# A change to a kernel

A Trainium2 kernel in raw Bass. Each change is traced through the code before it is run; then its result is given, and at the end why.

## The inputs

From the reference program:

~~~python
D_MODEL = 1024
BATCH = 1
SEQ = 256
DEPTH = 2
N_MIXERS = 2
Q_BLOCK = 128
ROPE_THETA = 10000.0
NORM_EPS = 1e-6
DIFF_HEAD_DIM = 64
DIFF_HEADS = D_MODEL // (2 * DIFF_HEAD_DIM)
DIFF_QK_WIDTH = DIFF_HEADS * 2 * DIFF_HEAD_DIM
DIFF_V_DIM = 2 * DIFF_HEAD_DIM
DIFF_V_WIDTH = DIFF_HEADS * DIFF_V_DIM
MLA_NOPE = 128
MLA_ROPE = 64
MLA_QK_DIM = MLA_NOPE + MLA_ROPE
MLA_V = 128
MLA_HEADS = D_MODEL // MLA_V
MLA_Q_LORA = 3 * D_MODEL // 8
MLA_KV_LORA = D_MODEL // 4
MLA_A_WIDTH = MLA_Q_LORA + MLA_KV_LORA + MLA_ROPE
N_GROUPS = 8
EXPERTS_PER_GROUP = 8
N_EXPERTS = N_GROUPS * EXPERTS_PER_GROUP
TOP_K = 2
EXPERT_FF = D_MODEL // 4
DEPTH_2 = 1
HEAD_DIM = 64
N_HEADS_SWA = D_MODEL // (2 * HEAD_DIM)
N_KV_SWA = max(1, N_HEADS_SWA // 4)
N_HEADS_FOX = D_MODEL // (2 * HEAD_DIM)
WINDOW = 128
BLOCK = 128
D_FF = ((8 * D_MODEL // 3 + 127) // 128) * 128
CONV_WIDTH = 3
EPS = 1e-6
NEG = -1e30
Q_A = N_HEADS_SWA * HEAD_DIM
KV_A = N_KV_SWA * HEAD_DIM
F_B = N_HEADS_FOX
def setup_inputs(seed=0):
    out = dict(first_inputs(seed))
    for name, value in second_inputs(seed + 1).items():
        if name != "x":
            out[name + "_2"] = value
    return out
def setup_inputs(seed=0):
    import zlib
    import numpy as np
    out = dict(_drawn_inputs(seed))
    spreads = {}
    factors = {'diff_lambda_k2': 4.106,
     'mla_q_a_norm': 5.603,
     'mla_kv_a_norm': 2.992,
     'mla_q_norm': 7.694,
     'mla_k_norm': 5.313,
     'moe_b_group': 3.882,
     'moe_b_expert': 3.93,
     'b_ada_2': 3.371,
     'g_attn_2': 7.717,
     'b_f_2': 3.42,
     'sinks_2': 170.309,
     'g_mlp_2': 4.803,
     'conv_b_2': 8.0}
    for name, (base, spread) in spreads.items():
        noise = np.random.default_rng([zlib.crc32(name.encode()), seed]).standard_normal(out[name].shape)
        drawn = base * np.exp(spread * noise) if base else spread * noise
        out[name] = __import__('jax').numpy.asarray(drawn.astype(out[name].dtype))
    for name, factor in factors.items():
        out[name] = (out[name] * factor).astype(out[name].dtype)
    return out
~~~

## The kernel

This version passes the check below. Parts that the changes do not touch are left out, as marked.

~~~python
import math
from contextlib import ExitStack
import numpy as np
import concourse.bass as bass
from concourse import mybir
ALU = mybir.AluOpType
ACT = mybir.ActivationFunctionType
F32 = mybir.dt.float32
I32 = mybir.dt.int32
AX = mybir.AxisListType.X
P = 128
S = 256
TT = S // P
D = 1024
DC = D // P
# ... lines 16 to 18 left out
NB = 512
RING = 12
# ... lines 21 to 27 left out
EXTRA = 4
# ... lines 29 to 33 left out
ROT = 64
MLA_Q, MLA_KV, MLA_QK, NOPE = 384, 256, 192, 128
# ... lines 36 to 39 left out
SPAN = 3 * P
# ... lines 41 to 69 left out
    diagonal, earlier = np.where(k <= q, q - k, FAR), np.where(q + P - k < WINDOW, q + P - k, FAR)
    dist = np.concatenate([diagonal, earlier, diagonal], 1)
    before = (np.arange(P)[:, None] < np.arange(P)[None, :]).astype(np.float32)
# ... lines 73 to 75 left out
KEPT = dict(ident=P, before=P, ones=P, rope=2 * TT * ROT, causal=SPAN)
LATER = dict(upto=P, dist=SPAN, experts=2 * P + 4 * E + 8)
def build(nc, t, out):
    with ExitStack() as ctx:
# ... lines 80 to 86 left out
        def sem(name):
            return Signal(ctx.enter_context(nc.semaphore(name)))
        counted_up = {}
        def shared(kind, total):
# ... lines 91 to 93 left out
            counted_up[kind][1] += total
# ... lines 95 to 97 left out
        hT = sb("hT", [P, DC, S])
# ... lines 99 to 102 left out
        pT = sb("pT", [P, 2 * SPAN])
# ... lines 104 to 109 left out
        ident, ones, before = at["ident"], at["ones"], at["before"]
        later = {}
        for name, width in LATER.items():
            later[name] = t["constants"][:, offset:offset + width]
# ... lines 114 to 134 left out
        eb = pT[:, 0:2 * FF].rearrange("p (b n) -> p b n", b=2)
        modrow = sb("modrow", [P, NB])
# ... lines 137 to 139 left out
        bank = [ctx.enter_context(nc.psum_tensor(f"bank{i}", [P, NB], F32)) for i in range(8)]
        mod_dram = nc.dram_tensor("mod_scratch", (6 * D,), F32, kind="Internal").ap()
        loaded = sem("loaded")
        unit_full = [sem(f"unit_full{i}") for i in range(RING + EXTRA)]
        unit_done = sem("unit_done")
        dve_step, pool_step = sem("dve_step"), sem("pool_step")
# ... lines 146 to 153 left out
        units = []
        cursor, filled, held = [0], [0] * (RING + EXTRA), [None] * (RING + EXTRA)
        def take(s, view=None, src=None):
            filled[s] += 1
            units.append((view, src, s, filled[s], held[s]))
            held[s] = len(units) - 1
            return held[s]
        def plan(view, src):
            cursor[0] += 1
            return take((cursor[0] - 1) % RING, view, src)
        def plan_experts():
            base = len(units)
# ... lines 166 to 169 left out
        def slot(u):
            s = units[u][2]
            return ring[:, s, :] if s < RING else BC[:, (s - RING) * UNIT:(s - RING + 1) * UNIT]
        def load_unit(sp, u):
            view, src, s, nth, earlier = units[u]
            if earlier is not None:
                sp.wait_ge(*unit_done(earlier + 1))
            sp.dma_start(view(slot(u)), src).then_inc(unit_full[s].sem, 16)
        def unit_here(pe, u):
            pe.wait_ge(*unit_full[units[u][2]](16 * units[u][3]))
        class Stage:
            tensor = vector = scalar = gpsimd = sync = staticmethod(lambda eng: None)
        def norm_stage(tile_ready, gain, shift=None, extra=(), late_root=False):
# ... lines 183 to 202 left out
            def turn(pe, tt):
                if late_root:
                    tile_ready(pe, tt)
                else:
                    pe.wait_ge(*scaled(tt + 1))
                rows = X if late_root else hn
                for c in range(DC):
                    i = nc.tensor.transpose(bank[4 + 2 * tt + c // 4][:, (c % 4) * P:(c % 4 + 1) * P],
                                            rows[:, tt, c:D:DC], ident)
                i.then_inc(turned.sem, 1)
            def evac(eng, tt, scalar):
# ... lines 214 to 216 left out
                for k in range(4):
                    c = k + 4 * scalar
                    dst, ps = hT[:, c, tt * P:(tt + 1) * P], bank[4 + 2 * tt + scalar][:, k * P:(k + 1) * P]
# ... lines 220 to 226 left out
                i.then_inc((out_a if scalar else out_v).sem, 1)
            def tile(pe, tt):
                pe.wait_ge(*out_v(tt + 1))
                pe.wait_ge(*out_a(tt + 1))
            def have_root(eng):
                eng.wait_ge(*rooted(TT))
# ... lines 233 to 244 stand in the diff
            products.product(pe, 1)
        def close_vector(dve, products, norm, first_added=True):
            if not first_added:
                products.add(dve, 0, 0)
            products.add(dve, 0, 1)
            norm.scale(dve, 0)
            products.add(dve, 1, 0)
            norm.evac(dve, 0, 0)
            products.add(dve, 1, 1)
            norm.scale(dve, 1)
            norm.evac(dve, 1, 0)
        def close_scalar(act, norm):
            for tt in range(TT):
                norm.square(act, tt)
                norm.evac(act, tt, 1)
        def close_vector_late(dve, products, norm, first_added=True):
# ... lines 261 to 264 left out
            norm.evac(dve, 0, 0)
            products.add(dve, 1, 1)
            norm.evac(dve, 1, 0)
        def close_tensor_short(pe, products, norm):
# ... lines 269 to 271 left out
            norm.turn(pe, 0)
        class OutStage:
            def __init__(self, blocks, add_to, heads_norm=None, gain=None):
                self.blocks, self.add_to, self.heads_norm, self.gain = blocks, add_to, heads_norm, gain
# ... lines 276 to 280 left out
            def turn_heads(self, pe, tt, g, heads_ready):
                heads_ready(pe, tt, g)
                for k in range(4):
                    c = 4 * g + k
                    i = nc.tensor.transpose(self.turn_bank(tt, g)[:, k * P:(k + 1) * P], hn[:, tt, c * P:(c + 1) * P], ident)
                i.then_inc(self.turned.sem, 1)
            def evac_heads(self, eng, tt, g):
                eng.wait_ge(*self.turned(2 * tt + g + 1))
                dst = hT[:, 4 * g:4 * g + 4, tt * P:(tt + 1) * P]
# ... lines 290 to 301 left out
            def pieces(self, pe, first, last):
                for k in range(first, last):
# ... lines 304 to 307 left out
                    u, view = self.blocks[n][1][g][0:2]
                    unit_here(pe, u)
                    i = nc.tensor.matmul(bank[2 + n][:, :], hT[:, c, 0:P], view(slot(u))[:, c % 4, :], start=(c == 0),
# ... lines 311 to 313 left out
            def product(self, pe, n):
                for u, view, cn, _ in self.blocks[n][1]:
                    unit_here(pe, u)
                    g = self.blocks[n][1].index((u, view, cn, False))
                    for c in range(4 * g, 4 * g + 4):
                        self.heads_in(pe, 1, c)
                        i = nc.tensor.matmul(bank[n][:, :], hT[:, c, P:S], view(slot(u))[:, c % 4, :], start=(c == 0),
                                             stop=(c == DC - 1))
                    i.then_inc(unit_done.sem, 1)
            def add(self, dve, tt, n):
                if tt == 0:
                    dve.wait_ge(*self.summed(n + 1))
                else:
                    dve.wait_ge(*unit_done(self.blocks[n][1][-1][0] + 1))
                self.add_to(tt, n, bank[2 * (1 - tt) + n][:, :]).then_inc(self.added.sem, 1)
            def ready(self, eng, tt):
                eng.wait_ge(*self.added(2 * (tt + 1)))
# ... lines 331 to 360 left out
                        self.heads_norm(dve, 0, 1)
                if i == (HEADS + 2 if self.heads_norm else HEADS):
                    self.evac_heads(dve, 0, 1)
                if i == 2 * HEADS - 1:
                    self.add(dve, 0, 0)
            def vector_end(self, dve):
# ... lines 367 to 373 stand in the diff
                return bank[sbanks[2 * (n % 2) + tt]]
            def last_unit(n):
                return blocks[n][1][-1][0]
            def tensor(pe):
                for n, (w, parts) in enumerate(blocks):
                    if n >= 2:
                        pe.wait_ge(*copied(2 * (n - 1)))
                    total = sum(p[2] for p in parts)
                    for tiles in ([(0,), (1,)] if n == 0 else [(0, 1)]):
                        if n == 0:
# ... lines 384 to 392 stand in the diff
                            if tiles[-1] == 1:
                                i.then_inc((unit_done if not keep else kept[0]).sem, 1)
            kept = [sem(name + "_kept")] if any(p[3] for b in blocks for p in b[1]) else [None]
            kept_of = {}
            count = 0
            for n, (w, parts) in enumerate(blocks):
                if parts[-1][3]:
                    count += 1
                    kept_of[n] = count
            def block_ready(eng, n):
                if n in kept_of:
                    eng.wait_ge(*kept[0](kept_of[n]))
                else:
                    eng.wait_ge(*unit_done(last_unit(n) + 1))
            def drain(eng):
                for n, (w, parts) in enumerate(blocks):
                    block_ready(eng, n)
                    for tt in range(TT):
                        evac(eng, n, tt, ps(n, tt)[:, 0:w]).then_inc(copied.sem, 1)
                    if fold:
                        fold(eng, n)
            st.tensor, st.drain, st.copied = tensor, drain, copied
            return st
        def square_units(w, ncols, order="(p c)", kc=DC, per=4, col0=0, nb=NB):
            src = w.rearrange("(p c) n -> p c n", c=kc) if order == "(p c)" else w.rearrange("(c p) n -> p c n", p=P)
            blocks = []
            for n0 in range(0, ncols, nb):
                wd = min(nb, ncols - n0)
                parts = []
                for c0 in range(0, kc, per):
                    cn = min(per, kc - c0)
                    def view(a, wd=wd, cn=cn):
                        return a[:, 0:cn * wd].rearrange("p (c n) -> p c n", c=cn)
                    u = plan(view, src[:, c0:c0 + cn, col0 + n0:col0 + n0 + wd])
                    parts.append((u, view, cn, False))
                blocks.append((wd, parts))
            return blocks
        def turn_stage(name, ready, jobs, scalar_only=False, fill_ready=None, bank0=4):
# ... lines 431 to 437 left out
            def tensor(pe):
                ready(pe)
                for f, fill in enumerate(fills):
# ... lines 441 to 444 left out
                    for k, (src, w, dst, scale) in enumerate(fill):
                        for tt in range(TT):
                            i = nc.tensor.transpose(bank[bank0 + f % 2][0:w, k * S + tt * P:k * S + (tt + 1) * P],
                                                    src(tt), ident)
                    i.then_inc(turned.sem, 1)
            def evac(eng, scalar):
                for f, fill in enumerate(fills):
# ... lines 452 to 454 left out
                    for k, (src, w, dst, scale) in enumerate(fill):
                        ps = bank[bank0 + f % 2][0:w, k * S:(k + 1) * S]
# ... lines 457 to 465 left out
            def vector(dve):
                evac(dve, False)
            def scalar(act):
                evac(act, True)
# ... lines 470 to 472 left out
            st.tensor, st.vector, st.scalar, st.ready = tensor, vector, scalar, done
            return st
        SC = BC[:, 8192:8192 + 6 * S].rearrange("p (b m s) -> p b m s", b=3, m=2)
        def attention_stage(name, ready, heads, scale, bias, out, filler=None, mix=False, sink=0, squares=None,
                            turned_in=pT, heads_ready=None, beside=None):
# ... lines 478 to 495 left out
            def tensor(pe):
                ready(pe)
# ... lines 498 to 509 left out
                def turn(i):
                    tt, h, w = place(i)
                    pe.wait_ge(*(mixed if mix else exped)(i + 1))
                    if i >= 1:
                        pe.wait_ge(*copied(i))
                    for m in range(outs):
                        for j in range(tt + 1):
                            x = nc.tensor.transpose(turn_bank[:, m * w + j * P:m * w + (j + 1) * P],
                                                    SC[:, i % 3, m, j * P:(j + 1) * P], ident)
                    x.then_inc(turned.sem, 1)
# ... lines 520 to 537 left out
                for i in range(items):
                    if i + ahead < items:
                        score(i + ahead)
                    turn(i)
# ... lines 542 to 652 left out
            st.tensor, st.vector, st.scalar, st.ready, st.masked = tensor, vector, scalar, done, masked
            return st
        n_loaded = [0]
        def start_sync(sp):
            def ld(dst, src, signal=loaded):
                sp.dma_start(dst, src).then_inc(signal.sem, 16)
# ... lines 659 to 669 stand in the diff
            ld(gains[:, 1, :, :], t["ffn_norm"].rearrange("l (p c) -> p l c", c=DC))
            ld(konst[:, P:], t["constants"][:, P:sum(KEPT.values())])
            ld(BC[:, 384:384 + ROT], t["diff_q_norm"][0].partition_broadcast(P))
            ld(BC[:, 448:448 + ROT], t["diff_k_norm"][0].partition_broadcast(P))
            for k, name in enumerate(("q1", "k1", "q2", "k2")):
                ld(BC[:, k * ROT:(k + 1) * ROT], t["diff_lambda_" + name][0].partition_broadcast(P))
            ld(ccol, t["c_2"].rearrange("a (p c) -> p (a c)", c=DC))
            ld(subln, t["diff_subln"].rearrange("a p -> p a"))
            ld(sinks, t["sinks_2"].partition_broadcast(P))
            ld(qk_gain[:, 0, :], t["mla_q_norm"][0].partition_broadcast(P))
            ld(qk_gain[:, 1, :], t["mla_k_norm"][0].partition_broadcast(P))
            ld(mla_gain[:, 0:3], t["mla_q_a_norm"].rearrange("a (p c) -> p (a c)", c=3))
            ld(mla_gain[:, 3:5], t["mla_kv_a_norm"].rearrange("a (p c) -> p (a c)", c=2))
            ld(mla_gain[:, 5:6], t["mla_q_norm"][0:1, 0:NOPE].rearrange("a p -> p a"))
            ld(mla_gain[:, 6:7], t["mla_k_norm"][0:1, 0:NOPE].rearrange("a p -> p a"))
            for layer in range(2):
                ld(router_b[:, layer, 0:GROUPS], t["moe_b_group"][layer].partition_broadcast(P))
                ld(router_b[:, layer, GROUPS:], t["moe_b_expert"][layer].partition_broadcast(P))
            ld(gains2[:, 0, :], t["g_attn_2"].rearrange("(p c) -> p c", c=DC))
            ld(gains2[:, 1, :], t["g_mlp_2"].rearrange("(p c) -> p c", c=DC))
            ld(f_bias, t["b_f_2"].partition_broadcast(P))
            assert n_loaded[0] == N_SMALL
        N_SMALL = 16 * 24
# ... lines 693 to 699 stand in the diff
        lam_exp = sem("lam_exp")
        lam_dot = sem("lam_dot")
        def have_small(eng):
            eng.wait_ge(*loaded(N_SMALL))
        n1 = norm_stage(lambda eng, tt: eng.wait_ge(*x_in[tt](16 * (2 - tt))), gains[:, 0, 0, :], extra=[(first, N_FIRST)],
                        late_root=True)
# ... lines 706 to 737 left out
        def copy_qkv(eng, n, tt, ps):
            n1.have_root(eng)
            return nc.scalar.activation(qkv[:, tt, n * NB:(n + 1) * NB], ps, ACT.Copy, scale=n1.rstd[:, tt:tt + 1])
# ... lines 741 to 743 left out
        def square_qk(act, n):
            if n >= 4:
                return
            for tt in range(TT):
                j = 2 * n + tt
                act.wait_ge(*p1.copied(j + 1))
# ... lines 750 to 757 stand in the diff
            sn1 = gtab[:, qk, 1, tt, 32:64].unsqueeze(1).broadcast_to([P, n_groups, 32])
            nc.vector.tensor_tensor(t1, x, cs, ALU.mult)
            nc.vector.tensor_tensor(t2[:, :, 0:32], x[:, :, 32:64], sn0, ALU.mult)
            dv.done(nc.vector.tensor_tensor(t2[:, :, 32:64], x[:, :, 0:32], sn1, ALU.mult))
            dv.done(nc.vector.tensor_tensor(t1, t1, t2, ALU.add))
        p1_qk = sem("p1_qk")
        def rope_vector(dve):
            for n in range(4):
                for tt in range(TT):
                    j = 2 * n + tt
                    x = qkv[:, tt, n * NB:(n + 1) * NB].rearrange("p (g d) -> p g d", d=ROT)
# ... lines 769 to 772 left out
                    t1 = rot1[:, 0, :].rearrange("p (g d) -> p g d", d=ROT)
                    t2 = rot1[:, 1, :].rearrange("p (g d) -> p g d", d=ROT)
                    rotate(dve, x, None, ROT, 8, n // 2, tt, t1, t2)
                    dve.wait_ge(*p1_rs(j + 1))
                    r = stat[:, 80 + 8 * (j % 2):88 + 8 * (j % 2)].unsqueeze(2).broadcast_to([P, 8, ROT])
                    dv.done(nc.vector.tensor_tensor(x, t1, r, ALU.mult))
# ... lines 779 to 785 left out
        qkT = BC[:, 0:8192].rearrange("p (j s) -> p j s", s=S)
# ... lines 787 to 792 left out
        t1 = turn_stage("t1", t1_ready, jobs)
        class Conditioning:
            def __init__(self, g0, g1, heads, at_bank):
                self.bank = bank[at_bank]
                w = t["w_ada_2"].rearrange("(p c) n -> p c n", c=DC)
                total = g1 - g0
                self.jobs = [[] for _ in range(heads)]
                self.copied = shared("mod_copied", total)
                self.stored = shared("mod_stored", 16 * total)
                self.total, self.g0 = total, g0
                for k in range(total * DC):
                    g, c = g0 + k // DC, k % DC
                    u = plan(lambda a: a, w[:, c, g * UNIT:(g + 1) * UNIT])
                    self.jobs[k * heads // (total * DC)].append((g, c, u))
            def tensor(self, pe, h):
                for g, c, u in self.jobs[h]:
                    if c == 0 and g > self.g0:
                        pe.wait_ge(*self.copied(g - self.g0))
                    unit_here(pe, u)
                    for q in range(4):
                        i = nc.tensor.matmul(self.bank[32 * q:32 * q + 32, :], cond_c[:, c:c + 1].broadcast_to([P, 32]),
                                             slot(u)[:, q * NB:(q + 1) * NB], start=(c == 0), stop=(c == DC - 1))
                    i.then_inc(unit_done.sem, 1)
            def scalar(self, act, h):
                for g, c, u in self.jobs[h]:
# ... lines 818 to 820 left out
                    act.wait_ge(*unit_done(u + 1))
# ... lines 822 to 827 left out
            def bank_read(self, eng):
                eng.wait_ge(*self.copied(self.total))
            def ready(self, eng):
                eng.wait_ge(*self.stored(16 * self.total))
# ... lines 832 to 839 left out
        def a1_ready(pe):
            t1.ready(pe)
            pe.wait_ge(*set_up(1))
            pe.wait_ge(*p1.copied(12))
# ... lines 844 to 863 left out
        def add_x(tt, n, ps):
            xs = X[:, tt, n * NB:(n + 1) * NB]
            return nc.vector.tensor_tensor(xs, xs, ps, ALU.add)
        def hT_lhs(c, tt):
            return hT[:, c, tt * P:(tt + 1) * P]
        o1 = OutStage(square_units(t["diff_w_out"][0], D, order="(c p)"), add_x, sub_norm, subln)
# ... lines 870 to 872 left out
        def moe(layer, name, x_ready, x_free, filler, after_norm=None):
            st = Stage()
            nrm = norm_stage(x_ready, gains[:, 1, layer, :], late_root=True)
            st.norm = nrm
# ... lines 877 to 919 left out
            xg = hT[:, :, :].rearrange("p c s -> p (c s)")[:, 0:DC * P].rearrange("p (c n) -> p c n", c=DC)
# ... lines 921 to 925 left out
            f_share_at, f_rows_at = BC[0:CAP, 6144:6144 + S], BC[0:CAP, 6400:6400 + D]
            f_share_2, f_table = BC[0:CAP, 7424:7424 + S], BC[:, 7680:7680 + 2 * TT * E]
            top = w[:, 48:50]
            equal, seen, e_logits = (w[:, a:a + 16].rearrange("p (t e) -> p t e", t=TT) for a in (0, 16, 32))
# ... lines 930 to 956 left out
            def tensor(pe):
# ... lines 958 to 1022 left out
                def block(b, m, kind, following, i=None):
                    n, u0 = kind.experts, base + m
                    def here(u):
                        s, nth = units[u][2:4]
                        pe.wait_ge(*unit_full[s](16 * nth if i is None else i * (16 * LOOPED) + 16 * nth))
                    tokens_in(b)
                    g = gate_up(kind.cap, [[slot(u0 + part * n + q) for q in range(n)] for part in range(2)])
                    for part in range(2):
                        for q in range(n):
                            here(u0 + part * n + q)
                        next(g).then_inc(unit_done.sem, n)
# ... lines 1034 to 1055 left out
                    next(g).then_inc(unit_done.sem, n)
# ... lines 1057 to 1112 left out
            def vector(dve):
# ... lines 1114 to 1220 left out
                def block(b, m, kind, following, i=None):
# ... lines 1222 to 1251 left out
                    nc.vector.tensor_copy(yrow[:, 0:NB], SIDE[0][:, :]).then_inc(rows_v.sem, 1)
# ... lines 1253 to 1256 left out
                over = dve.value_load(over_i[0:1, 0:1], min_val=0, max_val=S)
                with dve.If(over > 0):
# ... lines 1259 to 1266 left out
                    wait(nc.vector.scalar_tensor_tensor(out=f_col, in0=expert_no.unsqueeze(1).broadcast_to([P, TT, E]),
                                                        scalar=float(S), in1=excess, op0=ALU.mult, op1=ALU.add))
# ... lines 1269 to 1278 left out
                    with dve.Fori(0, E) as e:
                        with dve.Fori(0, WINDOWS) as k:
# ... lines 1281 to 1296 left out
                            nc.vector.tensor_copy(f_rows_at[:, 0:NB], SIDE[0][0:CAP, :])
                            nc.vector.tensor_copy(f_rows_at[:, NB:D], SIDE[1][0:CAP, :]).then_inc(f_rows.sem, 1)
            def scalar(act):
# ... lines 1300 to 1316 left out
                def block(b, m, kind, following, i=None):
# ... lines 1318 to 1326 left out
                    nc.scalar.activation(yrow[:, NB:D], SIDE[1][:, :], ACT.Copy).then_inc(rows_a.sem, 1)
# ... lines 1328 to 1333 left out
                over = act.value_load(over_i[0:1, 0:1], min_val=0, max_val=S)
# ... lines 1335 to 1340 left out
            def sync(sp):
                def load(m, w, expert, i=None):
                    u = base + m
                    s, earlier = units[u][2], units[u][4]
                    if m < RING or i is not None or m >= RING + EXTRA:
                        sp.wait_ge(*unit_done(earlier + 1 if i is None else i * (12 * PER) + (earlier + 1)))
                    expert_src = w[bass.ds(expert, 1), :, :].rearrange("e (p c) n -> p (e c n)", p=P)
                    sp.dma_start(slot(u), expert_src).then_inc(unit_full[s].sem, 16)
# ... lines 1349 to 1353 left out
                def ordered_block(m, kind, place, i=None):
                    load_block(m, kind, [sp.value_load(order_i[0:1, bass.ds(place + q, 1)] if i is not None else
                                                       order_i[0:1, place + q:place + q + 1], min_val=0, max_val=E - 1)
                                         for q in range(kind.experts)], i=i)
                x_free(sp)
# ... lines 1359 to 1361 left out
                sp.wait_ge(*ordered(1))
                ordered_block(18, PAIR, 0)
                with sp.Fori(0, LOOPED) as i:
# ... lines 1365 to 1368 left out
            def gpsimd(pool):
# ... lines 1370 to 1380 left out
                over = pool.value_load(over_i[0:1, 0:1], min_val=0, max_val=S)
# ... lines 1382 to 1391 left out
            st.product, st.add, st.ready = product, add, tile_done
            return st
        cond2 = Conditioning(1, 2, 8, 1)
        m1_base = len(units)
        m1 = moe(0, "m1", o1.ready, a1.ready, cond2)
        m1_units = (m1_base, m1_base + 3 * E)
        n2 = norm_stage(m1.ready, gains[:, 0, 1, :], late_root=True)
        A_WIDTH = MLA_Q + MLA_KV + ROT
        def copy_a(eng, n, tt, ps):
            n2.have_root(eng)
            return nc.scalar.activation(hn[:, tt, n * NB:n * NB + ps.shape[1]], ps, ACT.Copy, scale=n2.rstd[:, tt:tt + 1])
        pe_zeroed = sem("pe_zeroed")
        a_sq, a_rs = shared("sum_sq", 4), shared("sum_rs", 2)
        a_parts = [(0, MLA_Q), (MLA_Q, MLA_Q + MLA_KV)]
        def latent_scalar(act, k):
            a, b = a_parts[k]
            act.wait_ge(*pa.copied(2 * k + 2))
# ... lines 1409 to 1415 stand in the diff
                pool.wait_ge(*a_sq(2 * k + 2))
                r = stat[:, 448 + 2 * k:450 + 2 * k]
                po.done(nc.gpsimd.tensor_scalar(r, stat[:, 64 + 2 * k:66 + 2 * k], 1.0 / (b - a), EPS, ALU.mult, ALU.add))
                nc.gpsimd.tensor_tensor(r, r, half[:, 0:TT], ALU.pow).then_inc(a_rs.sem, 1)
        cT = BC[:, 8192:8192 + 5 * S].rearrange("p (c s) -> p c s", c=5)
        t3 = turn_stage("t3", lambda pe: pe.wait_ge(*pa.copied(2)),
# ... lines 1422 to 1424 left out
                        fill_ready=lambda pe, f: pe.wait_ge(*pa.copied(2 if f == 0 else 4)))
# ... lines 1426 to 1438 left out
        pq = project_stage("pq", lambda pe, tt: t3.ready(pe), lambda c, tt: cT[:, c, tt * P:(tt + 1) * P],
                           square_units(t["mla_w_qb"][0], 1536, kc=3, per=3, nb=2 * MLA_QK), copy_q,
# ... lines 1441 to 1443 left out
        for n in range(2):
            u = plan(lambda a: a.rearrange("p (c n) -> p c n", c=2), kv_src[:, :, n * 1024:(n + 1) * 1024])
            for hf in range(2):
                kv_blocks.append((NB, [(u, lambda a, hf=hf: a.rearrange("p (c n) -> p c n", c=2)[:, :, hf * NB:(hf + 1) * NB],
# ... lines 1448 to 1455 left out
        l_spare = (hn[:, :, :].rearrange("p t d -> p (t d)"), hT[:, :, :].rearrange("p c s -> p (c s)"))
# ... lines 1457 to 1466 left out
        pkv = project_stage("pkv", q_left, lambda c, tt: cT[:, 3 + c, tt * P:(tt + 1) * P], kv_blocks, copy_kv,
# ... lines 1468 to 1475 left out
        def heads_vector(dve):
            for tt in range(TT):
                nc.vector.tensor_copy(k_l[:, tt, :, NOPE:], hn[:, tt, MLA_Q + MLA_KV:A_WIDTH].unsqueeze(1)
# ... lines 1479 to 1499 left out
        nopeT = BC[:, 0:16 * S].rearrange("p (h k s) -> p h k s", h=HEADS, k=2)
        peT = BC[:, 16 * S:32 * S].rearrange("p (h k s) -> p h k s", h=HEADS, k=2)
# ... lines 1502 to 1509 left out
        def rotary_zero_gpsimd(pool):
            m1.ready(pool, 1)
            pool.wait_ge(*n2.rooted(TT))
            nc.gpsimd.memset(BC[ROT:P, 16 * S:32 * S], 0.0).then_inc(pe_zeroed.sem, 1)
        def l_turned(pe):
            pe.wait_ge(*pe_zeroed(1))
            t4q.ready(pe)
            t4k.ready(pe)
# ... lines 1518 to 1521 left out
        o2 = OutStage(square_units(t["mla_w_out"][0], D, order="(c p)"), add_x)
        a2 = attention_stage("a2", l_turned, [latent_head(h) for h in range(HEADS)], MLA_QK ** -0.5, causal_bias, o2)
        cond3 = Conditioning(2, 3, 8, 1)
        m2_base = len(units)
        m2 = moe(1, "m2", o2.ready, a2.ready, cond3, lambda pool: conditioning_gpsimd(pool))
# ... lines 1527 to 1530 left out
        def conditioning_gpsimd(pool):
            cond3.ready(pool)
# ... lines 1533 to 1545 left out
        n3 = norm_stage(m2.ready, modc[:, 1, :], shift=modc[:, 0, :], extra=[(mod_ready, 1)])
        z = A[:, 0:TT * HYB_IN].rearrange("p (t n) -> p t n", t=TT)
        QA, KA, VA, QB, KB, VB, FB = 0, 512, 640, 768, 1280, 1792, 2304
        in_src = t["w_in_2"].rearrange("(p c) n -> p c n", c=DC)
        def wide_unit(a):
            return a.rearrange("p (c n) -> p c n", c=DC)
        def z_unit(col):
            return plan(wide_unit, in_src[:, :, col:col + 2 * P])
        z_blocks = square_units(t["w_in_2"], 264, col0=VB + 2 * P)
        z_blocks.append((2 * P, [(z_unit(VB), wide_unit, DC, False)]))
        kv_unit = z_unit(KA)
        z_blocks.append((P, [(kv_unit, lambda a: wide_unit(a)[:, :, P:], DC, True)]))
# ... lines 1558 to 1564 stand in the diff
        z_out_v, z_out_a = sem("z_out_v"), sem("z_out_a")
        def z_left(eng, f):
            eng.wait_ge(*(z_out_a if f % 2 else z_out_v)(f // 2 + 1))
        def channel_bank(f):
            return bank[(2, 3, 0, 1, 2, 3, 2)[f]]
        def channel_block(pe, f, b):
            u = turned_units[f]
            unit_here(pe, u)
            w = wide_unit(slot(u))
            for c in range(DC):
                i = nc.tensor.matmul(channel_bank(f)[:, b * S:(b + 1) * S], w[:, c, b * P:(b + 1) * P],
                                     hT[:, c, :], start=(c == 0), stop=(c == DC - 1))
            if f == 0 or b == 1:
                i.then_inc(unit_done.sem, 1)
        def channels_tensor(pe):
            for f in range(5):
                if f < 4:
                    pe.wait_ge(*pz.copied(4 if f < 2 else 6))
# ... lines 1583 to 1607 left out
        def channels_evac(eng, f):
            eng.wait_ge(*unit_done(turned_units[f] + 1))
            ps = channel_bank(f)
            copy = (lambda dst, src: nc.scalar.activation(dst, src, ACT.Copy)) if f % 2 else nc.vector.tensor_copy
            pairs = ps[:, :].rearrange("p (j s) -> p j s", j=2)
            if f == 0:
                for kv in range(2):
                    for side in range(2):
                        i = copy(kT[side * ROT:(side + 1) * ROT, kv, :], ps[kv * ROT:(kv + 1) * ROT, 0:S])
# ... lines 1617 to 1623 left out
        fk = A[:, 5520:5520 + HEADS * S].rearrange("p (h s) -> p h s", h=HEADS)
# ... lines 1625 to 1630 left out
        fT = A[0:HEADS, 7568:7568 + S]
        def tables_gpsimd(pool):
            m2.ready(pool, 1)
            pool.wait_ge(*n3.rooted(TT))
            pool.dma_start(upto, later["upto"]).then_inc(table3.sem, 16)
            pool.dma_start(dist, later["dist"]).then_inc(table3.sem, 16)
        def forget_vector(dve):
            dve.wait_ge(*pz.copied(2))
# ... lines 1639 to 1653 left out
            nc.vector.tensor_copy(fT, bank[7][0:HEADS, 0:S]).then_inc(fx_rows.sem, 1)
# ... lines 1655 to 1671 left out
        def forget_turn(pe):
            pe.wait_ge(*fx_col(1))
            for tt in range(TT):
                i = nc.tensor.transpose(bank[7][0:HEADS, tt * P:(tt + 1) * P], f_sum[:, tt, :], ident)
            i.then_inc(fx_turned.sem, 1)
        def forget_spread(pe):
            pe.wait_ge(*fx_rows(1))
            for h in range(HEADS):
                i = nc.tensor.matmul(bank[4 + h // 2][:, (h % 2) * S:(h % 2 + 1) * S],
                                     ident[0:HEADS, h:h + 1].broadcast_to([HEADS, P]), fT, start=True, stop=True)
                if h % 2:
                    i.then_inc(fx_spread.sem, 1)
        def z_ready(pe):
            pe.wait_ge(*pz.copied(6))
# ... lines 1686 to 1699 left out
        pT3 = BC[:, 14 * S:20 * S]
        hbias = BC[:, 20 * S:24 * S].rearrange("p (b m s) -> p b m s", b=2, m=2)
# ... lines 1702 to 1726 left out
        scratch = [(pT[:, 0:NB], A[:, 7568:7568 + NB]), (BC[:, 7168:7168 + NB], BC[:, 7680:7680 + NB])]
# ... lines 1728 to 1736 left out
        def gated(k):
            def add(tt, n, ps):
                xs = X[:, tt, n * NB:(n + 1) * NB]
                product = scratch[k][n]
                dv.done(nc.vector.tensor_tensor(product, ps, gate_rows[k][:, n * NB:(n + 1) * NB], ALU.mult))
                return nc.vector.tensor_tensor(xs, xs, product, ALU.add)
            return add
        o3 = OutStage(square_units(t["w_out_2"], D, order="(c p)"), gated(0))
        a3 = attention_stage("a3", z_ready, [head_pair(h) for h in range(HEADS)], ROT ** -0.5, bias3, o3, sink=SWA_PAIRS,
                             turned_in=pT3, beside=forget_keys)
        n4 = norm_stage(o3.ready, modc[:, 3, :], shift=modc[:, 2, :])
        FB_ = DFF // P
        PAIRS = FB_ // 2
        up_src = t["w_up_2"].rearrange("(p c) n -> p c n", c=DC)
        down_src = t["w_down_2"].rearrange("(c p) n -> p c n", p=P)
        up_units = [[plan(lambda a: a.rearrange("p (c n) -> p c n", c=DC), up_src[:, :, c0 + j * 256:c0 + (j + 1) * 256])
                     for c0 in (DFF, 0)] for j in range(PAIRS)]
        down_units = [plan(lambda a: a.rearrange("p (c n) -> p c n", c=2), down_src[:, 2 * j:2 * j + 2, :])
                      for j in range(PAIRS)]
        hidT3 = BC[:, 0:FB_ * S].rearrange("p (b s) -> p b s", b=FB_)
# ... lines 1757 to 1762 left out
        raw_copied, raw_used, g_conv, g_exp, hid3 = (sem("raw_copied"), sem("raw_used"), sem("g_conv"), sem("g_exp"),
                                                     sem("hid3"))
        down_done, out_added = sem("down_done"), sem("out_added")
        def gate1_gpsimd(pool):
            m2.ready(pool, 1)
# ... lines 1768 to 1771 left out
        def gate2_gpsimd(pool):
            o3.ready(pool, 1)
            gate_gpsimd(pool, 1)
            pool.dma_start(g_fin, t["g_final_2"].partition_broadcast(P)).then_inc(fin_in.sem, 16)
        def mlp_tensor(pe):
            pe.wait_ge(*cw_in(64))
            n4.tile(pe, 0)
# ... lines 1779 to 1800 stand in the diff
                    for j in range(PAIRS):
                        u = down_units[j]
                        if tt == 0:
                            pe.wait_ge(*hid3(j + 1))
                            unit_here(pe, u)
                        w = units[u][0](slot(u))
                        for c in range(2):
                            for n in nb:
                                i = nc.tensor.matmul(bank[4 + 2 * tt + n][:, :], hidT3[:, 2 * j + c, tt * P:(tt + 1) * P],
                                                     w[:, c, n * NB:(n + 1) * NB], start=(j == 0 and c == 0),
                                                     stop=(j == PAIRS - 1 and c == 1))
                    i.then_inc(down_done.sem, 1)
        def mlp_scalar(act):
            for j in range(PAIRS):
                for h in range(2):
                    n = 2 * j + h
                    act.wait_ge(*unit_done(up_units[j][h] + 1))
                    if j >= 2:
                        act.wait_ge(*raw_used(n - 3))
                    nc.scalar.activation(raw[:, j % 2, h, :], bank[n % 4][:, :], ACT.Copy).then_inc(raw_copied.sem, 1)
                act.wait_ge(*g_conv(j + 1))
                nc.scalar.activation(ev, yv[:, 0, :, :], ACT.Exp, scale=-1.0).then_inc(g_exp.sem, 1)
        def mlp_vector(dve):
# ... lines 1824 to 1827 left out
            for j in range(PAIRS):
                for h in range(2):
                    dve.wait_ge(*raw_copied(2 * j + h + 1))
                    blocks = [((FB_ if h == 0 else 0) + 2 * j + b, raw[:, j % 2, h, b * S:(b + 1) * S], yv[:, h, b, :])
                              for b in range(2)]
                    for ch, x, y in blocks:
                        i = nc.vector.tensor_scalar(y, x, cw3[:, 2, ch:ch + 1], cw3[:, 3, ch:ch + 1], ALU.mult, ALU.add)
                    dv.done(i)
                    for back in (1, 2):
                        for ch, x, y in blocks:
                            i = nc.vector.scalar_tensor_tensor(out=y[:, back:], in0=x[:, 0:S - back],
# ... lines 1839 to 1879 left out
        def _(sp):
            def load(first, last):
                for u in range(first, last):
                    load_unit(sp, u)
            start_sync(sp)
            load(4, m1_units[0])
            m1.sync(sp)
            load(m1_units[1], m2_units[0])
            m2.sync(sp)
            load(m2_units[1], len(units))
            for tt in range(TT):
                sp.wait_ge(*result(tt + 1))
                sp.dma_start(out[0, tt * P:(tt + 1) * P, :], hn[:, tt, :]).then_inc(final_out.sem, 16)
            sp.wait_ge(*final_out(16 * TT))
        @block.gpsimd
        def _(pool):
            po.eng = pool
            po.done(nc.gpsimd.memset(half[:, :], -0.5))
            n1.root(pool)
# ... lines 1899 to 1901 left out
            n2.root(pool)
# ... lines 1903 to 1906 left out
            n3.root(pool)
            tables_gpsimd(pool)
            gate1_gpsimd(pool)
            bias_gpsimd(pool)
            n4.root(pool)
            gate2_gpsimd(pool)
# ... lines 1913 to 1918 stand in the diff
            setup_scalar(act)
            p1.drain(act)
            t1.scalar(act)
            a1.scalar(act)
            close_scalar(act, m1.norm)
            m1.scalar(act)
            close_scalar(act, n2)
            pa.drain(act)
# ... lines 1927 to 1932 left out
            close_scalar(act, m2.norm)
            m2.scalar(act)
            close_scalar(act, n3)
            pz.drain(act)
            forget_scalar(act)
            for f in (1, 3):
                channels_evac(act, f)
            a3.scalar(act)
            close_scalar(act, n4)
            mlp_scalar(act)
            last_scalar(act)
# ... lines 1944 to 1950 stand in the diff
            rope_vector(dve)
            t1.vector(dve)
            a1.vector(dve)
            close_vector_late(dve, o1, m1.norm)
            m1.vector(dve)
            close_vector_late(dve, m1, n2, first_added=False)
# ... lines 1957 to 1961 left out
            close_vector_late(dve, o2, m2.norm)
            m2.vector(dve)
            conditioning_vector(dve)
            close_vector(dve, m2, n3, first_added=False)
            forget_vector(dve)
            gate_vector(dve, 0)
            a3.vector(dve)
            close_vector(dve, o3, n4)
            mlp_vector(dve)
# ... lines 1971 to 1979 stand in the diff
            close_tensor(pe, o1, m1.norm)
            m1.tensor(pe)
            close_tensor_short(pe, m1, n2)
            pa.tensor(pe)
            t3.tensor(pe)
            pq.tensor(pe)
# ... lines 1986 to 1989 left out
            close_tensor(pe, o2, m2.norm)
            m2.tensor(pe)
            close_tensor_short(pe, m2, n3)
            pz.tensor(pe)
            channels_tensor(pe)
            a3.tensor(pe)
            close_tensor(pe, o3, n4)
            mlp_tensor(pe)
INPUTS = ["x", "attn_norm", "ffn_norm", "diff_w_in", "diff_q_norm", "diff_k_norm", "diff_lambda_q1",
          "diff_lambda_k1", "diff_lambda_q2", "diff_lambda_k2", "diff_subln", "diff_w_out", "mla_w_a",
# ... lines 2000 to 2003 left out
def kernel(**inputs):
# ... lines 2005 to 2008 left out
    for name in INPUTS:
        a = np.ascontiguousarray(inputs[name])
        arrays["in_" + name] = a
        tensors[name] = nc.dram_tensor("in_" + name, a.shape, mybir.dt.from_np(a.dtype), kind="ExternalInput").ap()
    arrays["in_constants"] = shape_constants()
    tensors["constants"] = nc.dram_tensor("in_constants", arrays["in_constants"].shape, F32,
                                          kind="ExternalInput").ap()
    out = nc.dram_tensor("out_0", (1, S, D), F32, kind="ExternalOutput").ap()
# ... lines 2017 to 2019 left out
~~~

## The check

Each version is built for the chip and then run in the instruction-level simulator with its race detector on. The run must end, and the outputs must be finite and agree with the reference within bounds. A version can fail by a data race, a semaphore race, a deadlock, NaN or inf, wrong values, a read of memory that it has not written, or a refusal by the build. The simulator fills memory that was never written with NaN and refuses most reads of bytes that still belong to an earlier tile.

## Change 1, to the kernel above

~~~diff
--- before.py
+++ after.py
@@ -233,12 +233,6 @@
             st.square, st.root, st.scale, st.turn, st.evac, st.tile = square, root, scale, turn, evac, tile
             st.rooted, st.have_root, st.rstd = rooted, have_root, rstd
             return st
-        def turned_tile(norm):
-            def ready(pe, tt):
-                if tt == 1:
-                    norm.turn(pe, 1)
-                norm.tile(pe, tt)
-            return ready
         def close_tensor(pe, products, norm):
             products.product(pe, 0)
             norm.turn(pe, 0)
@@ -367,7 +361,7 @@
                 if self.heads_norm:
                     self.heads_norm(dve, 1, 1)
                 self.evac_heads(dve, 1, 1)
-        def project_stage(name, ready, lhs, blocks, evac, fold=None, sbanks=(0, 1, 2, 3)):
+        def project_stage(name, ready, lhs, blocks, evac, fold=None, sbanks=(0, 1, 2, 3), turn_next=None, parted=None):
             st = Stage()
             copied = shared("product_copied", TT * len(blocks))
             def ps(n, tt):
@@ -384,9 +378,17 @@
                             ready(pe, tiles[0])
                         seen = 0
                         for u, view, cn, keep in parts:
-                            unit_here(pe, u)
+                            split = parted if parted and n == 0 and tiles[0] == 0 and seen == 0 else None
+                            if split:
+                                pe.wait_ge(*split(16))
+                            else:
+                                unit_here(pe, u)
                             for tt in tiles:
                                 for c in range(cn):
+                                    if split and c == cn // 2:
+                                        unit_here(pe, u)
+                                    if turn_next and n == 0 and tt == 0 and seen + c == total - 2:
+                                        turn_next(pe)
                                     i = nc.tensor.matmul(ps(n, tt)[:, 0:w], lhs(seen + c, tt), view(slot(u))[:, c, :],
                                                          start=(seen + c == 0), stop=(seen + c == total - 1))
                             seen += cn
@@ -659,11 +661,12 @@
                 if signal is loaded:
                     n_loaded[0] += 16
             x = t["x"][0].rearrange("(t p) d -> p t d", p=P)
-            ld(ident, t["constants"][:, 0:P], x_in[0])
             ld(X[:, 0, :], x[:, 0, :], x_in[0])
+            view, src = units[0][0:2]
+            ld(view(slot(0))[:, 0:2, :], src[:, 0:2, :], first_half_in)
             ld(gains[:, 0, :, :], t["attn_norm"].rearrange("l (p c) -> p l c", c=DC), first)
-            for u in range(2):
-                load_unit(sp, u)
+            ld(view(slot(0))[:, 2:4, :], src[:, 2:4, :], unit_full[0])
+            load_unit(sp, 1)
             ld(X[:, 1, :], x[:, 1, :], x_in[1])
             for u in range(2, 4):
                 load_unit(sp, u)
@@ -693,7 +696,7 @@
         first = sem("first")
         N_FIRST = 16
         x_in = [sem(f"x_in{tt}") for tt in range(TT)]
-        cleared = sem("cleared")
+        cleared, first_half_in = sem("cleared"), sem("first_half_in")
         w_in = t["diff_w_in"][0]
         in_blocks = square_units(w_in, 3072)
         set_up = sem("set_up")
@@ -750,8 +753,8 @@
                 if j >= 2:
                     act.wait_ge(*p1_ss(j - 1))
                 nc.scalar.activation(sq1[:, j % 2, :], qkv[:, tt, n * NB:(n + 1) * NB], ACT.Square).then_inc(p1_sq.sem, 1)
-        p1 = project_stage("p1", turned_tile(n1), lambda c, tt: hT[:, c, tt * P:(tt + 1) * P], in_blocks, copy_qkv,
-                           square_qk)
+        p1 = project_stage("p1", n1.tile, lambda c, tt: hT[:, c, tt * P:(tt + 1) * P], in_blocks, copy_qkv,
+                           square_qk, turn_next=lambda pe: n1.turn(pe, 1), parted=first_half_in)
         def rotate(dve, x, g, w, n_groups, qk, tt, t1, t2):
             cs = gtab[:, qk, 0, tt, :].unsqueeze(1).broadcast_to([P, n_groups, ROT])
             sn0 = gtab[:, qk, 1, tt, 0:32].unsqueeze(1).broadcast_to([P, n_groups, 32])
@@ -1409,7 +1412,8 @@
             for tt in range(TT):
                 nc.scalar.activation(BC[:, k * 1024 + tt * 512:k * 1024 + tt * 512 + b - a], hn[:, tt, a:b], ACT.Square,
                                      accum_out=stat[:, 64 + 2 * k + tt:65 + 2 * k + tt]).then_inc(a_sq.sem, 1)
-        pa = project_stage("pa", turned_tile(n2), hT_lhs, square_units(t["mla_w_a"][0], A_WIDTH), copy_a, latent_scalar)
+        pa = project_stage("pa", n2.tile, hT_lhs, square_units(t["mla_w_a"][0], A_WIDTH), copy_a, latent_scalar,
+                           turn_next=lambda pe: n2.turn(pe, 1))
         def latent_gpsimd(pool):
             pool.wait_ge(*pe_zeroed(1))
             for k, (a, b) in enumerate(a_parts):
@@ -1558,7 +1562,7 @@
         z_at = (VB + 2 * P, VB, VA)
         def copy_z(eng, n, tt, ps):
             return nc.scalar.activation(z[:, tt, z_at[n]:z_at[n] + ps.shape[1]], ps, ACT.Copy)
-        pz = project_stage("pz", turned_tile(n3), hT_lhs, z_blocks, copy_z)
+        pz = project_stage("pz", n3.tile, hT_lhs, z_blocks, copy_z, turn_next=lambda pe: n3.turn(pe, 1))
         kT = BC[:, 0:6 * S].rearrange("p (j s) -> p j s", s=S)
         qT = BC[:, 6 * S:14 * S].rearrange("p (j s) -> p j s", s=S)
         turned_units = [kv_unit] + [z_unit(col) for col in (QA, QA + 2 * P, QB, QB + 2 * P, KB, KB + 2 * P)]
@@ -1779,22 +1783,27 @@
             for k in range(4):
                 i = nc.tensor.transpose(bank[4][:, k * 64:k * 64 + 2 * FB_], cw_rows[:, k, :], ident[0:2 * FB_, 0:2 * FB_])
             i.then_inc(cw_turned3.sem, 1)
-            for j in range(PAIRS):
-                for h in range(2):
-                    n = 2 * j + h
-                    if n >= 4:
-                        pe.wait_ge(*raw_copied(n - 3))
-                    u = up_units[j][h]
-                    unit_here(pe, u)
-                    w = units[u][0](slot(u))
-                    for t0, t1 in ([(0, P), (P, S)] if n == 0 else [(0, S)]):
-                        if n == 0:
-                            turned_tile(n4)(pe, t0 // P)
-                        for b in range(2):
-                            for c in range(DC):
-                                i = nc.tensor.matmul(bank[n % 4][:, b * S + t0:b * S + t1], w[:, c, b * P:(b + 1) * P],
-                                                     hT[:, c, t0:t1], start=(c == 0), stop=(c == DC - 1))
-                    i.then_inc(unit_done.sem, 1)
+            def up(n, b, t0, t1):
+                w = units[up_units[n // 2][n % 2]][0](slot(up_units[n // 2][n % 2]))
+                for c in range(DC):
+                    i = nc.tensor.matmul(bank[n % 4][:, b * S + t0:b * S + t1], w[:, c, b * P:(b + 1) * P],
+                                         hT[:, c, t0:t1], start=(c == 0), stop=(c == DC - 1))
+                return i
+            for n in range(2):
+                unit_here(pe, up_units[0][n])
+                for b in range(2):
+                    if n == 1 and b == 1:
+                        n4.turn(pe, 1)
+                    up(n, b, 0, P)
+            n4.tile(pe, 1)
+            for n in range(2 * PAIRS):
+                if n >= 4:
+                    pe.wait_ge(*raw_copied(n - 3))
+                if n >= 2:
+                    unit_here(pe, up_units[n // 2][n % 2])
+                for b in range(2):
+                    i = up(n, b, P if n < 2 else 0, S)
+                i.then_inc(unit_done.sem, 1)
             pe.wait_ge(*cw_out(1))
             for tt in range(TT):
                 for nb in ([(0, 1)] if tt == 0 else [(0,), (1,)]):
@@ -1913,6 +1922,7 @@
             last_gpsimd(pool)
         @block.scalar
         def _(act):
+            act.dma_start(ident, t["constants"][:, 0:P]).then_inc(x_in[0].sem, 16)
             for tt in range(TT):
                 n1.square(act, tt)
                 n1.evac(act, tt, 1)
@@ -1944,7 +1954,7 @@
         @block.vector
         def _(dve):
             dv.eng = dve
-            nc.vector.memset(hT[:, 0:2, :], 0.0).then_inc(cleared.sem, 1)
+            nc.vector.memset(pT[:, 0:NB], 0.0).then_inc(cleared.sem, 1)
             for tt in range(TT):
                 n1.evac(dve, tt, 0)
             setup_vector(dve)
@@ -1971,9 +1981,12 @@
         @block.tensor
         def _(pe):
             pe.wait_ge(*cleared(1))
+            def multiply_cleared():
+                nc.tensor.matmul(bank[3][:, :], pT[:, 0:P], pT[:, 0:NB], start=True, stop=True)
             for _ in range(2):
-                nc.tensor.matmul(bank[7][:, :], hT[:, 0, 0:P], hT[:, 0:2, :].rearrange("p c s -> p (c s)"), start=True, stop=True)
+                multiply_cleared()
             n1.turn(pe, 0)
+            multiply_cleared()
             p1.tensor(pe)
             t1.tensor(pe)
             a1.tensor(pe)
~~~

### Trace

1. The diff in order.
- `turned_tile` is removed. It issued `norm.turn(pe, 1)` and then `norm.tile(pe, 1)`.
- `project_stage` gains `turn_next` and `parted`: turn 1 moves inside the tile 0 product, and the wait on the first unit can be split.
- `start_sync`: the `ident` load leaves SP. Unit 0 arrives in two DMAs, on `first_half_in` and `unit_full[0]`.
- New semaphore `first_half_in`.
- `p1`, `pa`, `pz` take the plain `tile` plus `turn_next`; only `p1` is parted.
- `mlp_tensor`: for n = 0 and 1 the tile 0 products (banks 0 and 1) come first, with `n4.turn(pe, 1)` before n=1, b=1. Tile 1 and all later n follow.
- ACT issues the `ident` DMA on `x_in[0]`.
- DVE clears `pT[:, 0:NB]` instead of two chunks of `hT`. PE warms up into bank 3 instead of bank 7, with a third matmul after turn 0.

2. Split unit 0. The view is [P, 4, 512] since `per=4`; chunks 0:2 go to `first_half_in`, 2:4 to `unit_full[0]`, 16 each. PE with n=0, tiles (0,), seen=0 waits `split(16)`. At c = 2 = cn//2 it runs `unit_here`, which wants 16*filled = 16. Tile 1 has split None and calls `unit_here` again. Each in-flight half has its own semaphore, and 16 is the full count, so both halves are landed when read. `load_unit(sp, 1)` and the loop from 2 keep every unit loaded once. `in_blocks` is the first visible plan, so units[0] is its first part.

3. `x_in[0]` now gets 16 from ACT's DMA and 16 from SP's. Can one meet the wait for the other? The tile 0 wait is `16 * (2 - 0)` = 32, the sum of both, so no partial count passes. Tile 1 uses `x_in[1](16)`; `ident` is covered by PE's earlier wait for 32. ACT issues the DMA before any wait, so it cannot block itself. `n_loaded` never counted this load, and N_SMALL stays right.

4. Warm-up. `pT` is 2*384 = 768 columns, so 0:512 fits. `cleared(1)` precedes the PE reads. Bank 3 is next used by p1 for n=1, tt=1, also on PE, where matmuls complete in program order. Turn 0 uses banks 4 and 5, so the third warm-up does not meet their evacuation. Whether `setup_vector` writes `pT` before PE's third read cannot be seen; its lines are left out, and nothing is rested on that.

5. `turn_next` in p1, pa, pz. Block 0 of each has total 8 (two parts of four), so it fires at seen+c = 6 with tt = 0, once. It writes banks 6 and 7 while bank 0 accumulates. The Trainium skill's PSUM page confines a `first_mm` clear to the bank written, so bank 0's partial sum survives. Does turn 1 need anything from the two remaining tile 0 matmuls? The increment is made only `if tiles[-1] == 1`, so nobody waits on tile 0's end. Evacuation of tile 1 writes `hT[:, c, P:S]`, while those two matmuls read 0:P: disjoint. Then `tile(pe, 1)` wants `out_v(2)` and `out_a(2)`, reachable after turn 1. No cycle here.

6. Bank use at these handovers. `OutStage.add` reads `bank[2 * (1 - tt) + n]`: banks 2, 3 for tile 0, banks 0, 1 for tile 1. For `pz`, tile 0 of block 0 goes to bank 0, and bank 1 (tt=1) only after turn 1. That order matters for the next step.

7. mlp accumulation groups. Within bank 0, up(0,0,0,P), up(0,1,0,P), then up(0,0,P,S), up(0,1,P,S) each finish eight matmuls before the next start. A later start clears bits, not finished data. Columns are 0:128, 256:384, 128:256, 384:512, all covered. Increments: n=0 and n=1 once each in the second loop, in unit order, so `unit_done` keeps its count. The transposes into bank 4 follow `n4.tile(pe, 0)`, as before.

8. mlp against the tail of o3. Is bank 1 free when `up(1, 0, 0, P)` writes it? DVE runs `close_vector(dve, o3, n4)`:
- add(0,0) already done or done first, add(0,1), scale 0
- add(1,0): reads bank 0
- evac(0,0): raises `out_v` to 1
- add(1,1): reads bank 1 through `gated(0)`, `tensor_tensor(product, ps, ...)`
- scale 1, then evac(1,0).

PE runs `product(pe, 1)` into bank 1, then `cw_in(64)`, `n4.tile(pe, 0)` (that is `out_v(1)`, `out_a(1)`), four transposes, then `unit_here` and 16 matmuls into bank 0. Bank 0 is safe: add(1,0) precedes `out_v(1)` on DVE.
Next come `unit_here(pe, up_units[0][1])` and `up(1, 0, 0, P)`, eight matmuls writing bank[1][:, 0:128]. `n4.turn(pe, 1)`, whose `scaled(2)` wait follows add(1,1), comes only before b=1.

9. Could another wait close this?
- `out_v(1)` is raised before add(1,1) in DVE's program.
- `out_a(1)`: ACT's evac(0,1) stands before `square(act, 1)`, which needs tile 1 of the sum. Evac's own waits are partly left out, but it cannot wait for the tile 1 root without ACT stopping on itself. A wait there for add(1,1) is not shown.
- `unit_here` for the second up unit waits for its DMA, whose slot was freed by the unit twelve plans earlier. o3 has only four units and up_units follow at once, so that unit predates o3's.
- `cw_in` is a load of the convolution weights; its issue lines are partly unseen, and nothing ties it to add(1,1).
- DVE's own wait before add(1,1) is on `unit_done` of o3's last unit, which orders the read after the o3 product, not before the next write.

The removed code reached bank 1 at n=1 only after `turned_tile(n4)(pe, 1)`. The new order drops that for n=1, b=0. So PE's write and DVE's read share bank 1, all quadrants, in the same columns, unordered. The bank 0 matmuls give distance in time, but no semaphore. The PSUM page's rule is to guard by bank × quadrant.

10. Later trips. n=4 waits `raw_copied(1)` and writes bank 0; n=21 waits `raw_copied(18)`, i.e. n=17 on bank 1. ACT waits `unit_done` for each n, and PE has issued 0 to 3 without needing ACT. No deadlock.

11. Ranking. The start-up changes and the three projections look sound as far as printed. The bank 1 write of `up(1, 0, 0, P)` against add(1,1) is unordered by the visible program and should be what a race detector reports. Wrong values would need PE to overtake DVE across sixteen matmuls, which is less likely. The forecast is a data race on PSUM bank 1.

Verdict before the run: it fails with a data race (chance of passing: 8 in 100).

### Result

The version failed with a data race.

~~~text
PsumBankConflict: PSUM bank conflict (core 0): PE WRITE(bank1) and the earlier DVE READ(bank1) both use PSUM bank 1, partitions 0-31, and nothing orders them: the earlier instruction is DVE instruction #1282 and engine PE is only synchronized with DVE instructions through #1281.
Prior Instruction I-5147 : DVE TensorTensor wait:S[unit_done]>=452 out=[dt.float32@A_set+7568:[[8192, 128], [1, 512]]] in=[dt.float32@bank1_set:[[512, 128], [1, 512]], dt.float32@BC_set+6656:[[10240, 128], [1, 512]]] op=AluOpType.mult  update:S[dve_step]++1
Current Instruction I-9534 :  PE Matmult wait:S[unit_full9]>=480 out=[dt.float32@bank1_set:[[512, 128], [1, 128]]] in=[dt.float32@hT_set:[[2048, 128], [1, 128]], dt.float32@ring_set+18432:[[24576, 128], [1, 128]]] start_tensor_calc=True stop_tensor_calc=False tile_size=(128, 128) tile_position=(0, 0) 
~~~

## Trying a fix

Steps 8 and 9 found it. DVE #1282 is the `mult` of `gated(0)` in add(1,1), reading bank 1; the PE Matmult is `up(1, 0, 0, P)`, synchronized only through #1281. `n4.turn(pe, 1)`, whose `scaled(2)` wait follows that read, must precede both blocks of n=1.

~~~diff
--- before.py
+++ after.py
@@ -1793,5 +1793,5 @@
                 unit_here(pe, up_units[0][n])
                 for b in range(2):
-                    if n == 1 and b == 1:
+                    if n == 1 and b == 0:
                         n4.turn(pe, 1)
                     up(n, b, 0, P)
~~~

The `scaled(2)` wait now stands before the first write to bank 1, and DVE raises it after add(1,1). The turn still lies between tile 0 products: two in bank 0 before it, two in bank 1 after it. No count changes. The eight matmuls of `up(1, 0, 0, P)` that now stand behind the turn signal nobody, so no cycle appears. The run reached this late stage, which speaks for the start-up; a hidden fault in the rest of the MLP is the remaining risk. Chance of passing: 90 in 100.

The patched version passed the check.

The pass confirms that the turn's wait orders the bank 1 read before both n = 1 blocks, and the start-up shows no further fault; the patched version was not run on a chip. The lines of `norm.scale` that raise `scaled` are left out, so that DVE raises it after add(1,1) rests on the order in `close_vector` and on the pass. It cures the race and gives up one tile 0 block ahead of the turn. The cause's "must precede both blocks of n=1" is too strong: only a wait must. `o3.ready(pe, 1)`, which waits for `added(4)`, would also do.

## Why change 1 failed

The rule is that two engines on one bank and quadrant need an ordering, whatever time seems to lie between them. It comes from the message and from the Trainium skill's PSUM page, which says that the hardware does not arbitrate: overlap raises `PSUM_COLLISION` and spoils reads. A chip is exposed, though sixteen bank 0 matmuls come first, so overlap depends on timing. Before the change, the turn inside `turned_tile(n4)(pe, 1)` protected bank 1.

The trace in hindsight. The forecast was right, and by the real cause; steps 8 and 9 decided it. One clause is false: step 10 says that PE issues 0 to 3 "without needing ACT", but `n4.tile` waits for `out_a`, which ACT raises in `close_scalar(act, n4)`. That stands before `mlp_scalar(act)`, so its finding of no deadlock holds. The recount agrees: 16 matmuls into bank 0, eight into `bank[1][:, 0:128]`, `raw_copied(18)` for n = 21 with n = 17 on the same bank, four units in o3. Step 4 left `setup_vector` open, and step 9 left `cw_in` and the waits of the scalar evacuation partly open, since those lines are left out. The message settles that none of step 9's waits orders add(1,1). The pass of the patched version speaks for the split unit, the `ident` load, the warm-up and the projections, all of which it keeps.

To carry over. When work is moved ahead of a wait that stood for a later tile, list every PSUM bank it touches and find, for each, every other engine's last access and the wait that covers it. A wait that covers bank 0 may be raised one instruction before the read of bank 1.
